# Transformer layer with retention, sparse attention, squared-ReLU MLP and embedding gate

A Trainium2 kernel in Tile, and a series of changes to it. Each change is traced through the code, then its result is given.

The kernel works on 512 tokens of width 1024 under `tc.manual_schedule()`; `run` walks a list of `Item`s and for each one splits its weight pieces, issues its matmuls and runs its post. Most products are three matmuls over rounded high and low halves (`mm3`), with weights streamed through the tags `raw` (3 slots), `hi` and `lo` (4 each). Work passed to `defer` is emitted after the matmuls of the next item that has `pe` and a cost above 0.25. PSUM is shared through `bank`, with two slots for `s` and `t` and one for `d` and `v`. The MLP up projection (`UpPair`, `ups`) forms a two-by-two block product from seven products per pair, summed in the banks `a`, `b` and `c`.

## The inputs

The reference program's inputs, by name, type and shape:

~~~text
x: float32 [1, 512, 1024]
p: float32 [1, 1, 512, 256]
positions: int32 [1, 512]
norm_mix_g: float32 [1, 1024]
w_in: float32 [1, 1024, 7984]
ret_gn_g: float32 [1, 2048]
w_ret_o: float32 [1, 2048, 1024]
cmp_pe_k: float32 [1, 32, 64]
cmp_k_w1: float32 [1, 2048, 256]
cmp_k_w2: float32 [1, 256, 64]
cmp_pe_v: float32 [1, 32, 64]
cmp_v_w1: float32 [1, 2048, 256]
cmp_v_w2: float32 [1, 256, 64]
w_nsa_o: float32 [1, 1024, 1024]
w_merge_gate: float32 [1, 1024, 2048]
w_out: float32 [1, 1024, 1024]
norm_mlp_g: float32 [1, 1024]
w_mlp_up: float32 [1, 1024, 4096]
w_mlp_down: float32 [1, 4096, 1024]
norm_ple_g: float32 [1, 1024]
w_ple_gate: float32 [1, 1024, 1024]
w_ple_proj: float32 [1, 256, 1024]
norm_final_g: float32 [1024]
~~~

## The kernel

This version passes the check below. Parts that the changes do not touch are left out, as marked.

~~~python
from contextlib import ExitStack
import numpy as np
import concourse.bass as bass
import concourse.tile as tile
from concourse import mybir
F32 = mybir.dt.float32
F32R = mybir.dt.float32r
I32 = mybir.dt.int32
AF = mybir.ActivationFunctionType
ALU = mybir.AluOpType
AX = mybir.AxisListType
PSUM = bass.MemoryType.PSUM
P = 128
S = 512
D = 1024
KT = D // P
NH = 8
NQ = 4
EPS = 1e-6
NEG = -1e30
GELU_C = 0.7978845608028654
MAGIC = 1.5 * 2.0**23
MAGIC_HI = 1.5 * 2.0**33
# ... lines 24 to 26 left out
HALF_SHUFFLE = [(j + 16) % 32 for j in range(32)]
C_ID, C_CADD, C_C01 = 0, 128, 256
C_INVR, C_SGNR, C_INVN, C_SGNN = 288, 289, 291, 292
C_COLS = 294
G_MIX, G_MLP, G_PLE, G_GN = 0, 8, 16, 24
class Piece:
# ... lines 33 to 43 left out
    def parts(self, c0=0, c1=None):
        return [(self, i) for i in range(c0 // self.width, -(-(c1 or self.n) // self.width))] if self.width else [(self, 0)]
    def cols(self, c0, c1):
        i = c0 // self.width
        c = slice(c0 - i * self.width, c1 - i * self.width)
        return self.hi[i][:, c], self.lo[i][:, c]
class Item:
    def __init__(self, cost, pe=None, post=None, parts=(), look=None, apart=False, eager=False):
        self.cost, self.pe, self.post, self.parts = cost, pe, post, tuple(parts)
        self.apart = apart
# ... lines 54 to 72 left out
def arrange(ops, rings):
# ... lines 74 to 78 left out
    while ops:
        best = None
        for i, op in enumerate(ops):
# ... lines 82 to 89 left out
            for tag in op.take:
                k = len(ring[tag]) - rings[tag]
                if k >= 0:
# ... lines 93 to 95 left out
                    t = max(t, ring[tag][k])
            if ok and (best is None or (t, op.prio) < best[:2]):
                best = t, op.prio, i
        t, _, i = best
        op = ops.pop(i)
        op.end = free[op.eng] = t + op.cost
        for tag in op.take:
            slot[tag, op] = len(ring[tag])
            ring[tag].append(None)
        for tag, taker in op.give:
            ring[tag][slot[tag, taker]] = op.end + lag[op.eng]
        out.append(op)
    return out
def layer_kernel(tc: tile.TileContext, a: dict, out: bass.AP):
    with ExitStack() as ctx:
        _layer_kernel(ctx, tc, a, out)
def _layer_kernel(ctx, tc, a, out):
    nc = tc.nc
    pe, act, dve, pool, sp = nc.tensor, nc.scalar, nc.vector, nc.gpsimd, nc.sync
    ctx.enter_context(tc.manual_schedule())
    open_pools = {}
    P_ = {}
    def open_(name, **kw):
        g = tc.tile_pool(name=name, reuse_waits="tile", **kw)
# ... lines 120 to 122 left out
    def close(*names):
        for n in names:
            open_pools.pop(n).__exit__(None, None, None)
# ... lines 126 to 130 left out
    def bank(tag, shape=(P, S)):
        return psp.tile(list(shape), F32, tag=tag, name="ps_" + tag, bufs={"s": 2, "t": 2}.get(tag, 1))
    psp.tile([P, 2 * S], F32, tag="s", name="ps_s", bufs=2)
# ... lines 134 to 136 left out
    def issue(p):
        if p.keep:
            if p.raw is None:
                p.raw = P_[p.keep].tile([P, p.n], F32, name=f"raw_{p.keep}_{p.mark}")
                p.load(sp)
        elif p.raw is None:
            assert pieces_[issued[0]] is p
            issued[0] += 1
            p.raw = wp.tile([P, p.n], F32, tag="raw", name="raw", bufs=3)
            p.load(sp)
    def split(n, low=True, eng=dve):
        split_part(*order[n], low, eng)
    def part_tile(p, i, c, tag):
        if p.keep:
            return P_[p.keep].tile([P, c.stop - c.start], F32R, name=f"{tag}_{p.keep}_{p.mark}_{i}")
        return wp.tile([P, c.stop - c.start], F32R, tag=tag, name=tag, bufs=4)
    def split_part(p, i, low=True, eng=dve):
        if not p.width and p.keep:
            return
        issue(p)
        if not p.width:
            return
        c = slice(i * p.width, min((i + 1) * p.width, p.n))
        if i not in p.hi:
            p.hi[i] = part_tile(p, i, c, "hi")
            act.activation(p.hi[i], p.raw[:, c], AF.Copy)
        if low and i not in p.lo:
            p.lo[i] = part_tile(p, i, c, "lo")
            eng.tensor_tensor(p.lo[i], p.raw[:, c], p.hi[i].bitcast(F32), op=ALU.subtract)
            if c.stop == p.n and not p.keep:
                used(p)
    def used(p):
        done.add(p)
        while issued[0] < len(pieces_) and (issued[0] < 3 or pieces_[issued[0] - 3] in done):
            issue(pieces_[issued[0]])
    def defer(fn):
        deferred.append(fn)
    def run(items):
        for it in items:
            order.extend(it.parts)
        for p, _ in order:
            if p not in pieces_ and not p.keep:
                pieces_.append(p)
        n = 0
        for it in items:
            for _ in it.parts:
                if not it.apart:
                    split(n)
                n += 1
            if it.pe:
                it.pe()
            for p, _ in it.parts:
                if not p.width and not p.keep:
                    used(p)
            if it.post and it.eager:
                it.post()
            ahead, j = it.look, n
            while ahead and j < len(order) and (order[j][0].raw is not None or order[j][0].keep):
                ahead -= bool(order[j][0].width)
                split(j, ahead > 0)
                j += 1
            if it.pe and it.cost > 0.25:
                for fn in [deferred.pop(0) for _ in range(len(deferred))]:
                    fn()
            if it.post and not it.eager:
                it.post()
    def mm3(ps, sh, sl, mh, ml, first, last, again=False):
        pe.matmul(ps, sh, mh, start=first, stop=False, skip_group_check=again)
        pe.matmul(ps, sh, ml, start=False, stop=False, skip_group_check=again)
        pe.matmul(ps, sl, mh, start=False, stop=last, skip_group_check=again)
    def dense(tag, pieces, xs, post, nsub=2, off=0):
        st = {}
        get, nk = xs
        mats = [(pieces[(k + off) // 8], (k + off) % 8 * P, k) for k in range(nk)]
        its, seen = [], set()
        for part in np.array_split(np.arange(nk), nsub):
            mine = [mats[i] for i in part]
            new = []
            for p, c, _ in mine:
                for q in p.parts(c, c + P):
                    if q not in seen:
                        seen.add(q)
                        new.append(q)
            def go(mine=mine):
                if "ps" not in st:
                    st["ps"] = bank(tag)
                x = get()
                for p, c, k in mine:
                    mm3(st["ps"], *p.cols(c, c + P), *x[k], k == 0, k == nk - 1)
            fin = (lambda: post(st["ps"])) if part[-1] == nk - 1 else None
            its.append(Item(0.65 * len(mine), go, fin, new))
        return its
    def rsqrt(v, n, tag, eng=dve):
        yi = sm.tile([P, n], I32, tag=tag + "y", name="rs_y")
        q = sm.tile([P, n], F32, tag=tag + "q", name="rs_q")
        r = sm.tile([P, n], F32, tag=tag + "r", name="rs_r")
        y = yi.bitcast(F32)
        dve.tensor_scalar(yi, v.bitcast(I32), -0.5, float(0x5F3759DF), op0=ALU.mult, op1=ALU.add)
        def then(o, x, c, op, z):
            if eng is pool:
                eng.tensor_single_scalar(x, x, c, op=op)
                eng.tensor_tensor(o, x, z, op=ALU.mult)
# ... lines 239 to 249 left out
    def parts(pool_, t, tag, name, late=False, **kw):
        hi = pool_.tile(list(t.shape), F32R, tag=tag + "h", name=name + "h", **kw)
        lo = pool_.tile(list(t.shape), F32R, tag=tag + "l", name=name + "l", **kw)
        act.activation(hi, t, AF.Copy)
        low = lambda: dve.tensor_tensor(lo, t, hi.bitcast(F32), op=ALU.subtract)
        if late:
            defer(low)
        else:
            low()
        return hi, lo
    T = {"blk": {}}
    cst = const.tile([P, C_COLS], F32, name="cst")
    gains = const.tile([P, 40], F32, name="gains")
    ident = cst[:, C_ID : C_ID + P]
    ident_r = const.tile([P, P], F32R, name="ident_r")
    mask_r = const.tile([P, 256], F32R, name="mask_r")
    ones = const.tile([P, 2], F32, name="ones")
    half_pi = const.tile([P, 1], F32, name="half_pi")
    gate = const.tile([P, NQ, 48], F32, name="gate")
    pp_dram = dram.tile([P, NQ, D], F32, name="pp_dram")
    w_up = a["w_mlp_up"].rearrange("(q i) k (j c) -> i j q k c", i=2, j=2)
    sums = {x: dram.tile([16, P, S], F32, name=f"sum_{x}") for x in ("s1", "s2", "s3", "s4")}
    def sum_steps(q):
        d = {x: t[q].rearrange("q k c -> (q k) c") for x, t in sums.items()}
        w = lambda i, j: w_up[i, j, q]
        t = {x: t[q] for x, t in sums.items()}
        todo = [("s1", w(1, 1), False), ("s3", w(0, 0), False), ("s1", w(1, 0), True), ("s3", w(1, 0), True), ("s2", w(0, 0), False), ("s2", t["s1"], True), ("s4", w(0, 1), False), ("s4", t["s2"], True)]
        return [lambda x=x, src=src, add_=add_: pool.dma_start(t[x], src, **(dict(accum_op=ALU.add, max_dma_last_dim=4 * S) if add_ else {})) for x, src, add_ in todo]
    def token_rstd(accs, tag, where="t"):
        def sums():
            ps = bank(where)
            for t in range(NQ):
                for i, acc in enumerate(accs):
                    pe.matmul(ps[:, 2 * t : 2 * t + 2], T[acc][:, t * P : (t + 1) * P], ones[:, 0:2], start=i == 0, stop=i == len(accs) - 1)
            T["ss"] = ps
        def after():
            v = sm.tile([P, NQ], F32, tag=tag + "v", name="v")
            dve.tensor_scalar(v, T["ss"][:, 0 : 2 * NQ].rearrange("p (t o) -> p t o", o=2)[:, :, 0], 1.0 / D, EPS, op0=ALU.mult, op1=ALU.add)
            T[tag] = rsqrt(v, NQ, tag)
        return Item(0.3, sums, after)
    def over_partitions(tag, dst, where="t"):
        def go():
            T["bc"] = bank(where)
            for t in range(NQ):
                pe.matmul(T["bc"][:, t * P : (t + 1) * P], T[tag][:, t : t + 1].broadcast_to([P, P]), ident, start=True, stop=True)
        return Item(0.9, go, lambda: act.activation(dst(), T["bc"], AF.Copy))
    items = []
    add = items.append
    def tables():
        H = S // 2
        def angles():
            ang, kk, kh = T["tb"] = [*(P_["n1"].tile([P, S], F32, name=f"tb{i}") for i in range(2)), P_["nx"].tile([P, S], F32, tag="nr1", name="tb2")]
# ... lines 302 to 306 left out
        def turns_():
            ang, kk, kh = T["tb"]
            dve.tensor_scalar_add(kh, kk, MAGIC_HI)
            dve.tensor_scalar_add(kh, kh, -MAGIC_HI)
            dve.tensor_tensor(kk, kk, kh, op=ALU.subtract)
        folds = [(c, x) for c in (TWO_PI_1, TWO_PI_2, TWO_PI_3) for x in (2, 1)]
        def folded(last):
            ang, kk, kh = T["tb"]
            for c, x in folds[3 * last : 3 * last + 3]:
# ... lines 316 to 319 left out
        def ends(n, name, cs, o):
# ... lines 321 to 328 left out
            if (name, o) == ("r", 1):
                act.activation(sm.tile([P, 1], F32, tag="tanh", name="tanh"), half_pi, AF.Tanh)
# ... lines 331 to 336 left out
    NV = 304
    w_nv = [Piece(a["w_nvg"][:, 3 * c : min(3 * c + 3, KT), :].rearrange("p k n -> p (k n)"), NV * min(3, KT - 3 * c), NV) for c in range(3)]
    def start():
        open_("oret", bufs=1)
        T["o_ret"] = P_["oret"].tile([P, KT, S], F32, name="o_ret")
        open_("kv", bufs=1)
        kv = P_["kv"]
        T["kc1"] = [kv.tile([P, 32 + 2 * S], F32R, name=f"kc1_{g}") for g in range(2)]
        T["kc2"] = [kv.tile([P, 32 + 2 * S], F32R, name=f"kc2_{g}") for g in range(2)]
        T["vcat"] = kv.tile([P, 2, 2, NQ, 128], F32R, name="vcat")
        T["vcmp"] = kv.tile([P, 2, 128], F32R, name="vcmp")
        hp = open_("h", bufs=1, side="right")
        T["h"] = [(hp.tile([P, S], F32R, name=f"h_hi{k}"), hp.tile([P, S], F32R, name=f"h_lo{k}")) for k in range(KT)]
        nx = open_("nx", bufs=1, side="right")
        T["cos_n"] = nx.tile([P, S], F32, name="cos_n")
        T["sin_n"] = nx.tile([P, S], F32, name="sin_n")
        ap = open_("a0", bufs=1, side="right")
        pT = ap.tile([P, 2, S], F32, name="pT")
        xT = T["xT"] = ap.tile([P, KT, S], F32, name="xT")
# ... lines 356 to 364 left out
        T["pos_i"] = nx.tile([P, S], I32, tag="nr2", name="pos_i")[:, 0 : S // 2]
# ... lines 366 to 372 left out
        T["acc"] = ap.tile([P, S], F32, name="acc")
        T["rb"] = ap.tile([P, S], F32, name="rb")
        for k in range(4):
            square_x(k)
        T["acc_b"] = ap.tile([P, S], F32, name="acc_b")
        pool.tensor_tensor(T["acc_b"], xT[:, KT - 2, :], xT[:, KT - 2, :], op=ALU.mult)
    def square_x(k):
        sq = T["acc"] if k == 0 else P_["a0"].tile([P, S], F32, tag="sq", name="sq", bufs=2)
# ... lines 381 to 384 left out
    for nh in range(2):
        for t in range(NQ):
            def go(nh=nh, t=t):
                w = w_pp[nh]
                T["pp"] = bank("dvss"[t])
                q = slice(t * P, (t + 1) * P)
                for k in range(2):
                    mm3(T["pp"], T["p"][k][0][:, q], T["p"][k][1][:, q], *w.cols(k * S, (k + 1) * S), k == 0, k == 1)
            def post(nh=nh, t=t):
                if (nh, t) == (1, 2):
                    make_h(0)
                if nh == 0 and t < 2:
                    for k in ((4, 5), (7,))[t]:
                        square_x(k)
                sb = P_["a0"].tile([P, S], F32, tag="pps", name="pp_sb", bufs=8)
                if nh == 0 and t % 2:
                    dve.tensor_scalar_mul(sb, T["pp"], 0.5)
                else:
                    act.activation(sb, T["pp"], AF.Copy, scale=0.5)
                sp.dma_start(pp_dram[:, t, nh * S : (nh + 1) * S], sb)
# ... lines 405 to 411 left out
    def make_h(k):
        if k < KT:
            t = T["ht", k] = P_["a0"].tile([P, S], F32, tag="ht", name="ht", bufs=3)
# ... lines 415 to 423 left out
    def rope_nsa(ps, scale=1.0, add=True):
        t1 = P_["nx"].tile([P, S], F32, tag="nr1", name="nr1")
        t2 = P_["nx"].tile([P, S], F32, tag="nr2", name="nr2")
# ... lines 427 to 444 left out
        def go(k=k):
            if k == 0:
                T["nv"] = [bank(x, (P, NV)) for x in ("d", "v", "s", "s")]
            w = w_nv[k // 3].cols(k % 3 * NV, (k % 3 + 1) * NV)
            for t in range(NQ):
                q = slice(t * P, (t + 1) * P)
                mm3(T["nv"][t], T["h"][k][0][:, q], T["h"][k][1][:, q], *w, k == 0, k == KT - 1)
        add(Item(1.5, go, post_nv if k == KT - 1 else None, w_nv[k // 3].parts(k % 3 * NV, (k % 3 + 1) * NV) if k > 1 else (), 2))
    def cmp_start():
        n1 = open_("n1", bufs=1)
        T["dup"] = [n1.tile([P, 2, S], F32, name=f"dup{i}") for i in range(2)]
        T["pes"] = n1.tile([P, 2, 16], F32, name="pes")
        T["w2"] = n1.tile([P, 2, 2, 128], F32, name="w2")
        sp.dma_start(T["pes"], a["cmp_pe"])
        sp.dma_start(T["w2"], a["cmp_w2"])
        T["mask"] = n1.tile([P, 256], F32, tag="gl1", name="mask")
# ... lines 461 to 471 left out
    def blocks(i, groups=(0, 1)):
        if 0 in groups:
            T["blk"][i] = P_["n1"].tile([P, 16, 64], F32, tag="blk", name="blk")
# ... lines 475 to 488 left out
    def post_kc(ps):
        t1 = rope_nsa(ps)
        defer(lambda: take_kc(t1))
# ... lines 492 to 497 left out
        def post(ps):
            t1 = rope_nsa(ps, 0.125)
            defer(lambda: take(t1))
# ... lines 501 to 516 left out
    def compress(i):
# ... lines 518 to 520 left out
        for c2 in range(2):
            def go(c2=c2):
                if c2 == 0:
                    st["pc"] = bank("st"[i])
                for c in (2 * c2, 2 * c2 + 1):
                    for j in range(4):
                        jj = 4 * c + j
                        r0 = 64 * (j % 2)
                        pe.matmul(st["pc"][r0 : r0 + 62, 0:256], T["blk"][i][:, jj, 0:62], w1[c].raw[:, j * 256 : (j + 1) * 256], start=jj < 2, stop=jj >= 14)
            def post(c2=c2):
                if i == 1:
                    load_cmp(0, 2 * c2)
                    load_cmp(0, 2 * c2 + 1)
                if c2 == 0:
                    return
                n1 = P_["n1"]
                pc = st["pcs"] = n1.tile([64, 256], F32, tag="pcs", name="pcs")
                act.activation(pc[0:62], st["pc"][64:126, 0:256], AF.Copy)
                dve.tensor_tensor(pc[0:62], pc[0:62], st["pc"][0:62, 0:256], op=ALU.add)
                pc = pc[0:62]
                sq = st["sq"] = n1.tile([64, 256], F32, tag="gl1", name="gl1")
                act.activation(sq[0:62], pc, AF.Square)
                dve.tensor_scalar(sq[0:62], sq[0:62], 0.044715, 1.0, op0=ALU.mult, op1=ALU.add)
                dve.tensor_tensor(sq[0:62], sq[0:62], pc, op=ALU.mult)
            its.append(Item(1.8, go, post, w1[2 * c2].parts() + w1[2 * c2 + 1].parts(), eager=True))
        def gelu():
            sq = st["sq"]
            gl = st["gl"] = P_["n1"].tile([64, 256], F32, tag="gl2", name="gl2")
# ... lines 549 to 555 left out
        def turned():
            st["ht"] = P_["n1"].tile([P, 2, 64], F32, tag="ht", name="ht")
# ... lines 558 to 587 left out
    def ret_start():
        open_("rt", bufs=1, side="right")
        rw = open_("rw", bufs=1, side="right")
        T["cos_r"] = rw.tile([P, S], F32, name="cos_r")
        T["sin_r"] = rw.tile([P, S], F32, name="sin_r")
    R = [dict() for _ in range(NH)]
    def rope_ret(h, which):
        def post(ps):
            rw = P_["rw"]
            t1 = rw.tile([P, S], F32, tag="t1", name="rope1")
            t2 = rw.tile([P, S], F32, tag="t2", name="rope2")
            cos, sin = T["cos_r"], T["sin_r"]
            dve.tensor_tensor(t1, ps, cos, op=ALU.mult)
            dve.tensor_tensor(t2[0:64], ps[64:128], sin[64:128], op=ALU.mult)
            dve.tensor_tensor(t2[64:128], ps[0:64], sin[0:64], op=ALU.mult)
            dve.tensor_tensor(t1, t1, t2, op=ALU.add)
            R[h][which] = parts(rw, t1, "r" + which, "r" + which, late=True)
        return post
    def head_dense(h):
        its = []
        def dec():
            R[h]["sil"] = P_["rw"].tile([P, 2, S], F32, tag="sil", name="sil", bufs=2)
        its.append(Item(0, dec))
        for e in range(2):
            def post_g(ps, e=e):
                th = P_["rw"].tile([P, S], F32, tag="t3", name="th")
# ... lines 614 to 617 left out
        def post_v():
            vh = P_["rw"].tile([P, NQ, 256], F32R, tag="vh", name="vh")
            vl = P_["rw"].tile([P, NQ, 256], F32R, tag="vl", name="vl")
# ... lines 621 to 628 left out
        for k2 in range(4):
            def go(k2=k2):
                if k2 == 0:
                    R[h]["pv"] = [bank("d", (P, 2, 256)), bank("v", (P, 2, 256))]
                if k2 == 2:
                    R[h]["dec"] = P_["rw"].tile([P, S], F32, tag="dec", name="dec")
                    sp.dma_start(R[h]["dec"], a["decay"][h])
                for t in range(NQ):
                    q = slice(t * P, (t + 1) * P)
                    for k in (2 * k2, 2 * k2 + 1):
                        w = wv[k // 4].cols(k % 4 * 256, (k % 4 + 1) * 256)
                        mm3(R[h]["pv"][t // 2][:, t % 2, :], T["h"][k][0][:, q], T["h"][k][1][:, q], *w, k == 0 and t % 2 == 0, k == KT - 1 and t % 2 == 1)
# ... lines 641 to 644 left out
    def head_core(h):
# ... lines 646 to 648 left out
        def inner(m2):
            def go():
                r["pi"] = [bank("t"), bank("t")]
                for i in range(2):
                    mb = 2 * m2 + i
                    c = slice(mb * P, (mb + 1) * P)
                    (qh, ql), (kh, kl) = r["q"], r["k"]
                    mm3(r["pi"][i][:, : S - mb * P], kh[:, c], kl[:, c], qh[:, mb * P :], ql[:, mb * P :], True, True)
            def post():
                for i in range(2):
                    mb = 2 * m2 + i
                    n = S - mb * P
                    t = P_["rw"].tile([P, S], F32, tag="t4", name="inn", bufs=2)
                    dve.tensor_tensor(t[:, :n], r["pi"][i][:, :n], r["dec"][:, :n], op=ALU.mult)
                    r["in"].append(parts(P_["rw"], t[:, :n], f"in{mb}", "in", late=True))
            return Item(0.8, go, post)
        its += [inner(0), inner(1)]
        def go():
            po = r["po"] = bank("s", (P, NQ, 256))
            vh, vl = r["v"]
            for nb in range(NQ):
                for mb in range(nb + 1):
                    ih, il = r["in"][mb]
                    c = slice((nb - mb) * P, (nb - mb + 1) * P)
                    mm3(po[:, nb, :], ih[:, c], il[:, c], vh[:, mb, :], vl[:, mb, :], mb == 0, mb == nb)
        def post():
            po = r["po"]
            mv = sm.tile([P, NQ, 2], F32, tag="mv", name="mv")
            bs = sm.tile([P, NQ, 6], F32, tag="bs", name="bs")
            for nb in range(NQ):
                dve.bn_stats(bs[:, nb, :], po[:, nb, :])
            for nb in range(NQ):
                dve.bn_aggr(mv[:, nb, :], bs[:, nb, :])
            ve = sm.tile([P, NQ], F32, tag="ve", name="ve")
            dve.tensor_scalar_add(ve, mv[:, :, 1], EPS)
            rs = rsqrt(ve, NQ, "gn", pool if h < NH - 1 else dve)
            on = r["on"] = P_["rw"].tile([P, NQ, 256], F32, tag="on", name="on")
            def normed():
                for nb in range(NQ):
                    dve.tensor_scalar(on[:, nb, :], po[:, nb, :], mv[:, nb, 0:1], rs[:, nb : nb + 1], op0=ALU.subtract, op1=ALU.mult)
            defer(normed)
# ... lines 690 to 695 left out
        def gated():
            r["ret"] = []
            for e in range(2):
                t = P_["rw"].tile([P, S], F32, tag="t4", name="gated", bufs=2)
                g = G_GN + 2 * h + e
                dve.scalar_tensor_tensor(t, r["pt"][:, e, :], gains[:, g : g + 1], r["sil"][:, e, :], op0=ALU.mult, op1=ALU.mult)
                hi = P_["rt"].tile([P, S], F32R, tag=f"rth{h % 2}{e}", name="rth")
                lo = P_["rt"].tile([P, S], F32R, tag=f"rtl{h % 2}{e}", name="rtl")
# ... lines 704 to 714 left out
                def post(ps, n=n):
                    o = T["o_ret"][:, n, :]
                    if pr == 0:
                        act.activation(o, ps, AF.Copy)
                    else:
                        dve.tensor_tensor(o, ps, o, op=ALU.add)
# ... lines 721 to 757 left out
    def q_rope(quad, pr, ps):
        st = {}
        def turn():
            st["t"], st["t2"] = rope_nsa(ps(), add=False)
        def both():
            pool.tensor_tensor(st["t"], st["t"], st["t2"], op=ALU.add)
        def hi():
            if pr == 0:
                q_cat[quad] = P_["q"].tile([P, 4, S], F32R, tag="q", name="qcat")
# ... lines 767 to 777 left out
        def post(ps):
            turn, both, hi, lo = q_rope(i // 2, i % 2, lambda: ps)
            turn()
            both()
            defer(lambda: (hi(), lo()))
# ... lines 783 to 787 left out
    def att_start():
        close("rt")
        nf = open_("nf", bufs=1, side="right")
        T["nsa"] = [nf.tile([P, 2, S], F32, name=f"nsa{i}") for i in range(4)]
        open_("th", bufs=3, side="right")
        open_("aw", bufs=1, side="right")
        T["pch"] = P_["aw"].tile([P, S], F32R, name="pch")
        act.activation(T["pch"][64:128], T["h"][0][0][64:128].bitcast(F32), AF.Copy, scale=0.0)
    add(Item(0, att_start))
    class Unit:
# ... lines 798 to 807 left out
        def begin(self):
            aw = P_["aw"]
            self.sc = aw.tile([P, 4, 32], F32, tag="sc", name="sc", bufs=4)
            self.nm = aw.tile([P, 4, 2], F32, tag="nm", name="nm", bufs=4)
            self.su = aw.tile([P, 4, 3], F32, tag="su", name="su", bufs=4)
            self.pr = aw.tile([P, 4, 2, self.nk], F32, tag=f"pr{self.qt}", name="pr")
# ... lines 814 to 833 left out
        def seen(self, j):
            return self.s[j][:, self.base : self.base + 256 * (self.qt + 1)].rearrange("p (b r j) -> p r b j", r=2, j=P)
# ... lines 836 to 851 left out
        def cmp_shift(self):
            cm = P_["aw"].tile([P, 4], F32, tag="cm", name="cm", bufs=2)
            dve.tensor_reduce(cm, self.sc, axis=AX.X, op=ALU.max)
            dve.tensor_tensor(self.sc, self.sc, cm.unsqueeze(2).broadcast_to([P, 4, 32]), op=ALU.subtract)
        def cmp_exp(self):
            act.activation(self.sc, self.sc, AF.Exp)
        def ratios(self):
            sc, su = self.sc, self.su
            dve.tensor_reduce(su[:, :, 0], sc, axis=AX.X, op=ALU.add)
            rr = self.rr = P_["aw"].tile([P, 4, 3], F32, tag="rr", name="rr", bufs=4)
# ... lines 862 to 877 left out
        def high_c(self):
            act.activation(T["pch"][0:32], self.ptc[0:32], AF.Copy)
        def low_c(self):
            dve.tensor_tensor(T["pch"][32:64], self.ptc[0:32], T["pch"][0:32].bitcast(F32), op=ALU.subtract)
# ... lines 882 to 889 left out
        def high(self, i):
            hi = P_["aw"].tile([P, S], F32R, tag="pth", name="pth", bufs=2)
            act.activation(hi, self.t[i], AF.Copy)
            self.pt[i] = [hi]
        def low(self, i):
            lo = P_["aw"].tile([P, S], F32R, tag="ptl", name="ptl", bufs=2)
# ... lines 896 to 903 left out
        def take_low(self):
            self.ol = P_["aw"].tile([64, S], F32, tag="ol", name="ol")
# ... lines 906 to 966 left out
    def gate_ret(n, prio):
        o = lambda: T["o_ret"][:, n, :]
        def post(op, ps, last, first):
            th = op("act", 0.48, lambda: act.activation(ps(), ps(), AF.Tanh, scale=0.5), [last])
            op("dve", 0.66, lambda: dve.scalar_tensor_tensor(o(), ps(), 1.0, o(), op0=ALU.add, op1=ALU.mult), [th], give=[("d", first)])
        return fill_ops(Piece(a["w_merge_gate"][n]), prio, post)
    th = {}
    def gate_nsa(n, prio):
        def tanh(ps):
            th[n] = P_["th"].tile([P, S], F32, tag="th", name="th")
            act.activation(th[n], ps(), AF.Tanh, scale=0.5)
        def post(op, ps, last, first):
            op("act", 0.48, lambda: tanh(ps), [last], give=[("d", first)])
        return fill_ops(Piece(a["w_merge_gate"][8 + n]), prio, post)
    q_done = {0: [], 1: [], 2: [], 3: []}
    q_taken = {}
    def q_fill(i, prio):
        quad, pr = i // 2, i % 2
        def post(op, ps, last, first):
            rope, both, hi, lo = q_rope(quad, pr, ps)
            r = op("dve", 2.0, rope, [last], take=["nr"], give=[("d", first)])
            x = op("pool", 1.25, both, [r])
            h = op("act", 1.04, hi, [x], take=["q"] * (pr == 0))
            if pr == 0:
                q_taken[quad] = h
            q_done[quad].append(op("pool", 2.46, lo, [h], give=[("nr", r)]))
# ... lines 993 to 1001 left out
    for i, u in enumerate(units):
        mine, s_, turned = u.ops(i, q_done[u.quad], turned)
        ops += mine
        scored.setdefault(u.quad, []).extend(s_)
    for quad, s_ in scored.items():
        ops.append(Op("dma", 0.0, None, s_, give=[("q", q_taken[quad])]))
    rings = {"s": 2, "t": 2, "v": 1, "d": 1, "pth": 2, "ptl": 2, "pch": 1, "ol": 1, "raw": 3, "hi": 4, "lo": 4, "nr": 1, "q": 2}
    rings.update({f"pr{qt}": 1 for qt in range(NQ)})
    ops = arrange(ops, rings)
    for i, op in enumerate(ops):
        if isinstance(op.fn, Item):
            op.fn.apart, op.fn.look, op.fn.cost = True, 0, 0
            add(op.fn)
        elif op.fn:
# ... lines 1016 to 1025 left out
    BANKS = ("d", "v", "t", "t", "s", "s")
    turn_ = [2]
    def next_bank():
        turn_[0] += 1
        return BANKS[turn_[0] % len(BANKS)]
# ... lines 1031 to 1034 left out
    def gate_items(n):
        def post(ps):
            th[n] = P_["mw"].tile([P, S], F32, tag="th", name="th", bufs=3 + 2)
            act.activation(th[n], ps, AF.Tanh, scale=0.5)
        return dense(next_bank(), [Piece(a["w_merge_gate"][8 + n])], hs, post)
    def merge_items(n):
        def post_m(ps):
            t = P_["mw"].tile([P, S], F32, tag="t", name="mt")
            dve.scalar_tensor_tensor(t, th[n], 1.0, ps, op0=ALU.add, op1=ALU.mult)
            dve.tensor_tensor(t, t, T["o_ret"][:, n, :], op=ALU.add)
            hi = P_["mp"].tile([P, S], F32R, name=f"m_hi{n}")
            lo = P_["mp"].tile([P, S], F32R, name=f"m_lo{n}")
            act.activation(hi, t, AF.Copy, scale=0.5)
            dve.scalar_tensor_tensor(lo, t, 0.5, hi.bitcast(F32), op0=ALU.mult, op1=ALU.subtract)
            ms.append((hi, lo))
        return dense(next_bank(), [Piece(a["w_nsa_o"][n])], (lambda: T["nsa_p"], KT), post_m)
    for q, it in enumerate(gate_items(3) + gate_items(3 + 1)):
        items += [it, Item(0, None, lambda q=q: nsa_parts(q))]
    for n in range(KT):
        items += merge_items(n)
        if n + 3 + 2 < KT:
            items += gate_items(n + 3 + 2)
    def out_start():
        close("mw", "np", "th", "nf", "nx", "h")
        xp = open_("xp", bufs=1, side="right")
        T["x1"] = [xp.tile([P, S], F32, name=f"x1_{n}") for n in range(KT)]
        T["rb2"] = xp.tile([P, S], F32, name="rb2")
        T["gt"] = {}
        for k in range(KT // 2):
            for i in range(4):
                T["gt"][i, k] = [xp.tile([P, S], F32R, tag=f"gt{x}{i}{k}", name="gt") for x in "hl"]
# ... lines 1066 to 1069 left out
    SEVEN = ("x00", "x10", "x11", "t1", "t2", "t3", "t4")
    def seventh(x, k):
        i = SEVEN.index(x)
        hi, lo = T["gt"][i // 2, k]
        c = slice(i % 2 * (S // 2), i % 2 * (S // 2) + S // 2)
        return hi[:, c], lo[:, c]
    def taken(x, k, v, sign=1.0):
        hi, lo = seventh(x, k)
        act.activation(hi, v, AF.Copy, scale=sign)
        if sign == 1.0:
            defer(lambda: dve.tensor_tensor(lo, v, hi.bitcast(F32), op=ALU.subtract))
        else:
            defer(lambda: dve.scalar_tensor_tensor(lo, v, sign, hi.bitcast(F32), op0=ALU.mult, op1=ALU.subtract))
    def combined(n, g):
        x = T["x1"][n]
        H = S // 2
        k = n % 4
        if n < 4:
            t = T["gf32"][k] = P_["gp"].tile([P, S], F32, name=f"gf{k}")
            act.activation(t, x, AF.Copy, scale=gains[:, g + n : g + n + 1])
            taken("x00", k, t[:, :H])
            def differ():
                d = T["gd", k] = P_["gp"].tile([P, H], F32, name=f"gd{k}")
                dve.tensor_tensor(d, t[:, :H], t[:, H:], op=ALU.subtract)
                taken("t1", k, d)
            differ()
            return
        t = P_["ew"].tile([P, S], F32, tag="t1", name="gf")
        act.activation(t, x, AF.Copy, scale=gains[:, g + n : g + n + 1])
        t0, d = T["gf32"][k], T["gd", k]
        taken("x10", k, t[:, :H])
        taken("x11", k, t[:, H:])
        dve.tensor_tensor(d, d, t[:, H:], op=ALU.add)
        taken("t2", k, d, -1.0)
        dve.tensor_tensor(t0[:, H:], t[:, H:], t0[:, H:], op=ALU.subtract)
        taken("t3", k, t0[:, H:])
        dve.tensor_tensor(t0[:, :H], d, t[:, :H], op=ALU.subtract)
        taken("t4", k, t0[:, :H])
    def gained(n, g, acc, seven=False):
        x = T["x1"][n]
        if seven:
            combined(n, g)
        else:
            hi, lo = T["gx"][n]
            gc = gains[:, g + n : g + n + 1]
            act.activation(hi, x, AF.Copy, scale=gc)
            dve.scalar_tensor_tensor(lo, x, gc, hi.bitcast(F32), op0=ALU.mult, op1=ALU.subtract)
        if n == 0:
            T[acc] = P_["ew"].tile([P, S], F32, tag="acc", name="acc")
            act.activation(T[acc], x, AF.Square)
        else:
            sq = P_["ew"].tile([P, S], F32, tag="sq", name="sq")
            act.activation(sq, x, AF.Square)
            dve.tensor_tensor(T[acc], T[acc], sq, op=ALU.add)
    for n in range(KT):
        def load_x(n=n):
            T["xs", n] = P_["ew"].tile([P, S], F32, tag="xs", name="xs")
            sp.dma_start(T["xs", n], a["xT"][:, n, :])
        def post_x(ps, n=n):
            dve.tensor_tensor(T["x1"][n], ps, T["xs", n], op=ALU.add)
            gained(n, G_MLP, "acc1", True)
        add(Item(0, load_x))
        items += dense(next_bank(), [Piece(a["w_out"][n])], (lambda: ms, KT), post_x)
    hid = {}
    H = S // 2
    class UpPair:
        def __init__(self, q):
            self.q = q
            self.w = {"m1": w_up[0, 0, q], "m2": w_up[0, 1, q], "p4": w_up[1, 1, q], "p5": sums["s1"][q], "p6": sums["s2"][q], "p7": sums["s3"][q], "p3": sums["s4"][q]}
        def product(self, name, piece, col):
            ps_, x, first = {"p5": ("b", "t1", True), "m1": ("a", "x00", True), "m2": ("c", "x10", True), "p6": ("a", "t2", False), "p3": ("b", "x11", False),
                             "p7": ("a", "t3", False), "p4": ("a", "t4", False)}[name]
            def go():
                if first:
                    tag = {"a": "dv"[self.q % 2], "b": "t", "c": "s"}[ps_]
                    setattr(self, ps_, bank(tag, (P, H)))
                ps = getattr(self, ps_)
                for k in range(4):
                    mm3(ps, *piece.cols(col + k * P, col + k * P + P), *seventh(x, k), first and k == 0, k == 3, not first)
            return Item(1.4, go, getattr(self, "after_" + name, None), piece.parts(col, col + S))
        def after_p5(self):
            self.s5 = P_["ew"].tile([P, H], F32, tag="sq", name="s5")
            act.activation(self.s5, self.b, AF.Copy)
        def after_m1(self):
            self.s = P_["ew"].tile([P, S], F32, tag="xs", name="s12")
            act.activation(self.s[:, :H], self.a, AF.Copy)
        def after_m2(self):
            self.r0 = P_["ew"].tile([P, S], F32, tag="t1", name="r0")
            dve.tensor_tensor(self.r0[:, :H], self.c, self.s[:, :H], op=ALU.add)
        def after_p6(self):
            act.activation(self.s[:, H:], self.a, AF.Copy)
# ... lines 1161 to 1163 left out
        def after_p7(self):
            self.r1 = P_["ew"].tile([P, S], F32, tag="acc", name="r1")
# ... lines 1166 to 1169 left out
        def squares(self, i, t):
            n = 2 * (self.q % 8) + i
            hi = P_["hid"].tile([P, S], F32R, tag=f"hh{n}", name="hh")
            lo = P_["hid"].tile([P, S], F32R, tag=f"hl{n}", name="hl")
            dve.scalar_tensor_tensor(t, t, 0.0, t, op0=ALU.min if i else ALU.max, op1=ALU.mult)
            act.activation(hi, t, AF.Copy)
            defer(lambda: dve.tensor_tensor(lo, t, hi.bitcast(F32), op=ALU.subtract))
            hid[self.q // 8, n] = hi, lo
    def ups(hf):
        qs = [UpPair(8 * hf + i) for i in range(8)]
        order_ = [("p5", 0), ("m1", 0), ("p5", 1), ("m1", 1), ("m2", 0)]
        for i in range(6):
            order_ += [("p6", i)] + [("m1", i + 1)] * (i > 0) + [("p3", i), ("p7", i), ("p5", i + 2), ("m2", i + 1), ("p4", i)]
        order_ += [("p6", 6), ("m1", 7), ("p3", 6), ("m2", 7), ("p7", 6), ("p6", 7), ("p4", 6), ("p7", 7), ("p3", 7), ("p4", 7)]
        assert len(order_) == 56
        out_ = []
        for i in range(0, 56, 2):
            pc = Piece([qs[q].w[x] for x, q in order_[i : i + 2]])
            out_ += [qs[q].product(x, pc, c * S) for c, (x, q) in enumerate(order_[i : i + 2])]
        return out_
    def down(hf, n):
        def post(ps):
            x = T["x1"][n]
            t = P_["ew"].tile([P, S], F32, tag="t1", name="dn")
            dve.tensor_tensor(t, ps, T["rb2"], op=ALU.mult)
            dve.tensor_tensor(x, x, t, op=ALU.add)
            if hf == 1:
                if n == 0:
                    T["gx"] = [tuple(P_["xp"].tile([P, S], F32R, tag=f"gt{x}{i % 4}{i // 4}", name="gx") for x in "hl") for i in range(KT)]
                gained(n, G_PLE, "acc2")
        ps_ = [Piece(a["w_mlp_down"][hf, n, c]) for c in range(2)]
        return dense(("d", "v", "s", "s")[n % 4], ps_, (lambda: [hid[hf, i] for i in range(16)], 16), post, 4)
    def over_squared():
        it = over_partitions("n1", lambda: T["rb2"], "s")
        it.post = lambda: act.activation(T["rb2"], T["bc"], AF.Square)
        return it
    def mlp_start():
        close("gp", "mp", "oret")
        fp = open_("fp", bufs=1)
        T["gf"] = fp.tile([P, D], F32, name="gf")
        T["ss2"] = fp.tile([P, NQ, 3], F32, name="ss2")
        open_("hid", bufs=1)
    def load_pp():
        xp = P_["xp"]
        free = [f"gt{x}{i}{k}" for k in (2, 3) for i in range(4) for x in "hl"]
        T["x2"] = [xp.tile([P, S], F32R, tag=free[i], name="x2t").bitcast(F32) for i in range(8)]
        T["pp8"] = [xp.tile([P, S], F32R, tag=free[8 + i], name="ppx").bitcast(F32) for i in range(8)]
# ... lines 1217 to 1224 left out
        return T["pp8"][2 * t + i][:, c0 - i * S : c1 - i * S]
    add(Item(0, mlp_start))
    u0 = ups(0)
    items += u0[:8] + [token_rstd(("acc1",), "n1", "s")] + u0[8:16] + [over_squared()] + u0[16:]
    items += sum((down(0, n) for n in range(KT)), [])
    items += ups(1)
    dn = [down(1, n) for n in range(KT)]
    items += dn[0] + [Item(0, load_pp)] + sum(dn[1:], [])
    def ple_start():
        close("hid")
# ... lines 1235 to 1240 left out
        def go():
            T["xt"] = bank("t")
            for k in range(4):
                pe.transpose(T["xt"][:, k * P : (k + 1) * P], T["x1"][4 * f2 + k][:, t * P : (t + 1) * P], ident)
        return Item(0.44, go, lambda: dve.tensor_tensor(x2(t, f.start, f.stop), T["xt"], pp(t, f.start, f.stop), op=ALU.add))
    def rhalf():
        T["rh"] = sm.tile([P, NQ], F32, tag="rh", name="rh")
        dve.tensor_scalar_mul(T["rh"], T["n2"], 0.5)
    pw = {}
    def finish(t, c0, c1, ps, col, gained_=True):
# ... lines 1251 to 1253 left out
        def gate_():
            st["th"] = P_["ew"].tile([P, S], F32, tag="t1", name="pth")
# ... lines 1256 to 1260 left out
        def square():
            sq = P_["ew"].tile([P, S], F32, tag="sq", name="sq")
            act.activation(sq[:, : c1 - c0], x(), AF.Square, accum_out=T["ss2"][:, t, col : col + 1])
            if gained_:
                pool.tensor_tensor(x(), x(), T["gf"][:, f], op=ALU.mult)
        return gate_, take, square
    def deliver(t, cols):
        st = {}
        def factors():
            ss = T["ss2"][:, t, :]
            v = sm.tile([P, 1], F32, tag="fv", name="fv")
            dve.tensor_scalar(v, ss[:, 0:1], 1.0 / D, EPS, op0=ALU.mult, op1=ALU.add)
            for c in range(1, cols):
                dve.scalar_tensor_tensor(v, ss[:, c : c + 1], 1.0 / D, v, op0=ALU.mult, op1=ALU.add)
            st["r"] = rsqrt(v, 1, "fn")
        def scaled():
            r = st["r"]
            o = P_["fw"].tile([P, D], F32, tag="o", name="o", bufs=4)
            rows = slice(t * P, (t + 1) * P)
            act.activation(o[:, 0:S], x2(t, 0, S), AF.Copy, scale=r[:, 0:1])
            (act if cols == 3 else sp).dma_start(out[rows, 0:S], o[:, 0:S])
            if cols == 3:
                c = S + S // 2
                dve.tensor_scalar_mul(o[:, S:c], x2(t, S, c), r[:, 0:1])
# ... lines 1285 to 1290 left out
    def ple(nh, t, k, ps, c0=0, c1=S):
        kk = k % 2
        w = w_pg[nh][k // 2].cols(kk * S + c0, kk * S + c1)
        mm3(ps[:, : c1 - c0], T["gx"][k][0][:, t * P : (t + 1) * P], T["gx"][k][1][:, t * P : (t + 1) * P], *w, k == 0, k == KT - 1)
    first = []
    for k in range(KT):
        for t in range(NQ):
            def go(k=k, t=t):
                if k == t == 0:
                    for i, x in enumerate(("d", "v", "s", "s")):
                        pw[0, i] = bank(x)
                ple(0, t, k, pw[0, t])
            first.append(Item(0.65, go, None, [(w_pg[0][k // 2], k % 2)] if t == 0 else ()))
            if k > 1 and t % 2:
                first.append(Item(0.0, None, lambda i=2 * (k - 2) + t // 2: split_part(w_pg[1][i // 2], i % 2, True, pool)) if 2 * (k - 2) + t // 2 < 8 else Item(0))
    turns = [turn_x(t, f2) for f2 in range(2) for t in range(NQ)]
    items += weave(first[:16], turns[:4])
    items += [token_rstd(("acc2",), "n2"), Item(0, None, rhalf)]
    items += weave(first[16:], turns[4:])
    behind = []
    f_ = [finish(t, 0, S, lambda t=t: pw[0, t], 0) for t in range(NQ)]
# ... lines 1312 to 1316 left out
    for t in range(NQ):
        for c0, c1 in ([(0, S)] if t < NQ - 1 else [(0, S // 2), (S // 2, S)]):
            for k2 in range(4):
                def go(t=t, c0=c0, c1=c1, k2=k2):
                    if k2 == 0:
                        pw[1, t, c0] = bank(next(banks))
                    for k in (2 * k2, 2 * k2 + 1):
                        ple(1, t, k, pw[1, t, c0], c0, c1)
# ... lines 1325 to 1328 left out
            gate_, take, square = finish(t, S + c0, S + c1, lambda t=t, c0=c0, n=c1 - c0: pw[1, t, c0][:, :n], 1 + (c0 > 0), c0 == 0)
            if t == NQ - 1 and c0 == 0:
                behind.extend([gate_, take])
                held = square
# ... lines 1333 to 1340 left out
def _tiles(w):
    k, n = w.shape
    return w.reshape(k // D, KT, P, n // P, P).transpose(0, 3, 2, 1, 4).reshape(k // D, n // P, P, KT * P)
def _wide(w, n, kt):
    k, m = w.shape
    return w.reshape(k // (P * kt), kt, P, m // n, n).transpose(3, 0, 2, 1, 4).reshape(m // n, k // (P * kt), P, kt * n)
# ... lines 1347 to 1369 left out
def layout(x, p, positions, norm_mix_g, w_in, ret_gn_g, w_ret_o, cmp_pe_k, cmp_k_w1, cmp_k_w2, cmp_pe_v, cmp_v_w1, cmp_v_w2,
# ... lines 1371 to 1376 left out
    def rot(v):
        return v.reshape(D, -1, 64)[:, :, perm].reshape(D, -1)
    def cols(v):
        return v.reshape(-1, P).T
    def w1(v, pm):
        return v.reshape(16, 2, 64, 256)[:, :, pm, :].reshape(16, P, 256).reshape(4, 4, P, 256).transpose(0, 2, 1, 3).reshape(4, P, 1024)
    def pe_(v, pm):
        return v.reshape(16, 2, 64)[:, :, pm].reshape(16, P).T
    def w2(v):
        return np.concatenate([v, v], 1).reshape(2, P, P).transpose(1, 0, 2)
# ... lines 1387 to 1414 left out
def kernel(**inputs):
# ... lines 1416 to 1419 left out
    for name, v in layout(**{k: np.asarray(v) for k, v in inputs.items()}).items():
        v = np.ascontiguousarray(v)
        arrays[f"in_{name}_dram"] = v
        aps[name] = nc.dram_tensor(f"in_{name}_dram", v.shape, mybir.dt.from_np(v.dtype), kind="ExternalInput").ap()
    out = nc.dram_tensor("out_0_dram", (S, D), F32, kind="ExternalOutput").ap()
# ... lines 1425 to 1429 left out
~~~

## The check

Each version is built for the chip and then run in the instruction-level simulator with its race detector on. The run must end, and the outputs must be finite and agree with the reference within bounds. A version can fail by a data race (a PSUM bank conflict among them), a semaphore race, a deadlock, NaN or inf, wrong values, a read of memory that it has not written, or a refusal by the build. The simulator fills memory that was never written with NaN and refuses most reads of bytes that still belong to an earlier tile. Tile gives a tile its slot at its first write; tiles of one tag take their slots in the order in which the code first writes them, while other ready work may be reordered; a deadlock over slots is found when the kernel is built.

## Change 1, to the kernel above

~~~diff
--- before.py
+++ after.py
@@ -1099,12 +1099,14 @@
         t0, d = T["gf32"][k], T["gd", k]
         taken("x10", k, t[:, :H])
         taken("x11", k, t[:, H:])
-        dve.tensor_tensor(d, d, t[:, H:], op=ALU.add)
-        taken("t2", k, d, -1.0)
-        dve.tensor_tensor(t0[:, H:], t[:, H:], t0[:, H:], op=ALU.subtract)
-        taken("t3", k, t0[:, H:])
-        dve.tensor_tensor(t0[:, :H], d, t[:, :H], op=ALU.subtract)
-        taken("t4", k, t0[:, :H])
+        pool.tensor_tensor(d, d, t[:, H:], op=ALU.add)
+        pool.tensor_tensor(t0[:, H:], t[:, H:], t0[:, H:], op=ALU.subtract)
+        pool.tensor_tensor(t0[:, :H], d, t[:, :H], op=ALU.subtract)
+        def rest():
+            taken("t2", k, d, -1.0)
+            taken("t3", k, t0[:, H:])
+            taken("t4", k, t0[:, :H])
+        defer(rest)
     def gained(n, g, acc, seven=False):
         x = T["x1"][n]
         if seven:
@@ -1139,6 +1141,7 @@
         def product(self, name, piece, col):
             ps_, x, first = {"p5": ("b", "t1", True), "m1": ("a", "x00", True), "m2": ("c", "x10", True), "p6": ("a", "t2", False), "p3": ("b", "x11", False),
                              "p7": ("a", "t3", False), "p4": ("a", "t4", False)}[name]
+            end = {"m1": True, "p5": True}.get(name, True)
             def go():
                 if first:
                     tag = {"a": "dv"[self.q % 2], "b": "t", "c": "s"}[ps_]
~~~

The change moves three subtractions and additions of `combined` from the vector engine to `pool` and defers the `t2`, `t3` and `t4` splits through `rest`. Two things are to be checked: whether the `lo` halves that `taken` defers from inside `rest` are written before the products that read them, and whether `d` and `t0` stay readable past `close("gp", ...)` in `mlp_start`.

`run` flushes only in items with `it.pe and it.cost > 0.25`, and it pops the whole list before calling anything, so a function deferred during a flush waits for the next one. For `n == 7` the last `w_out` post defers `rest`. `Item(0, mlp_start)` has cost 0 and flushes nothing. `u0[0]`, a `p5`, runs `rest`; `u0[1]`, an `m1`, writes its three `lo` halves. These two products read `t1` and `x00`, filled for `n < 4`. The first readers of `t2`, `t3` and `t4` are `u0[5]`, `u0[7]` and `u0[10]`, so each half is written first.

`d` and `t0` for `k == 3` took their slots when `n == 3` wrote them, and a release waits for all accessors, including those in `u0[0]` and `u0[1]`. `mlp_start` names `T["gf"]` and `T["ss2"]` and opens `hid` but writes nothing there, and a slot is given at the first write. The posts of `u0[0]` to `u0[4]`, `after_p5`, `after_m1` and `after_m2`, write `ew` tiles only. No new tile takes `gp` bytes before the last read.

Verdict: it passes the check.

Result: the version passed the check.

## Change 2, on top of change 1

~~~diff
--- before.py
+++ after.py
@@ -1129,7 +1129,7 @@
             sp.dma_start(T["xs", n], a["xT"][:, n, :])
         def post_x(ps, n=n):
             dve.tensor_tensor(T["x1"][n], ps, T["xs", n], op=ALU.add)
-            gained(n, G_MLP, "acc1", True)
+            defer(lambda: gained(n, G_MLP, "acc1", True))
         add(Item(0, load_x))
         items += dense(next_bank(), [Piece(a["w_out"][n])], (lambda: ms, KT), post_x)
     hid = {}
@@ -1141,7 +1141,6 @@
         def product(self, name, piece, col):
             ps_, x, first = {"p5": ("b", "t1", True), "m1": ("a", "x00", True), "m2": ("c", "x10", True), "p6": ("a", "t2", False), "p3": ("b", "x11", False),
                              "p7": ("a", "t3", False), "p4": ("a", "t4", False)}[name]
-            end = {"m1": True, "p5": True}.get(name, True)
             def go():
                 if first:
                     tag = {"a": "dv"[self.q % 2], "b": "t", "c": "s"}[ps_]
~~~

The change defers the call of `gained` in `post_x` to a later item's flush and removes the unused local `end`. Two things are to be checked: whether the last deferred `gained` may still read and write the `gp` tiles after `mlp_start` closes that pool, and whether all halves in `T["gt"]` and the sum `T["acc1"]` are written before the items that read them.

`post_x` of `n == 7` appends `gained`; `Item(0, mlp_start)` closes `gp` at cost 0 without a flush, and `u0[0]` then calls it. There `combined` rewrites `d` and `t0` of `k == 3`. `rest` reads them in `u0[1]`, and its `lo` halves read them in `u0[2]`. Both tiles took their slots in the first `w_out` item of `n == 4`, which runs `gained` of `n == 3`, and a release waits for every accessor. `mlp_start` writes no tile of `fp` or `hid`, and the posts of `u0[0]` to `u0[4]` write only `ew` tiles. The late reads and writes therefore meet their own bytes.

For `n < 4` the high halves of `x00` and `t1` come in the first `w_out` item of `n + 1`, the low ones in its second, before `u0[0]` and `u0[1]` read them. For `n == 7`, `x10` and `x11` are complete in `u0[1]` and read in `u0[4]` and `u0[6]`. `t2`, `t3` and `t4` are complete in `u0[2]` and read from `u0[5]` on. The eighth term of `T["acc1"]` is added in `u0[0]`, and `token_rstd` follows `u0[7]`.

Verdict: it passes the check.

Result: the version passed the check.

## Change 3, on top of change 2

~~~diff
--- before.py
+++ after.py
@@ -1202,7 +1202,7 @@
         ps_ = [Piece(a["w_mlp_down"][hf, n, c]) for c in range(2)]
         return dense(("d", "v", "s", "s")[n % 4], ps_, (lambda: [hid[hf, i] for i in range(16)], 16), post, 4)
     def over_squared():
-        it = over_partitions("n1", lambda: T["rb2"], "s")
+        it = over_partitions("n1", lambda: T["rb2"])
         it.post = lambda: act.activation(T["rb2"], T["bc"], AF.Square)
         return it
     def mlp_start():
@@ -1227,7 +1227,7 @@
         return T["pp8"][2 * t + i][:, c0 - i * S : c1 - i * S]
     add(Item(0, mlp_start))
     u0 = ups(0)
-    items += u0[:8] + [token_rstd(("acc1",), "n1", "s")] + u0[8:16] + [over_squared()] + u0[16:]
+    items += u0[:8] + [token_rstd(("acc1",), "n1")] + u0[8:16] + [over_squared()] + u0[16:]
     items += sum((down(0, n) for n in range(KT)), [])
     items += ups(1)
     dn = [down(1, n) for n in range(KT)]
~~~

The change moves the PSUM tiles of `token_rstd` and `over_squared` in the first `ups` pass from tag `s` to tag `t`. Two things are to be checked: whether a slot of `t` is free for `T["bc"]` given the `b` tiles still awaiting `p3` after `u0[8:16]`, and whether `T["ss"]` gets and releases its slot without blocking the next `p5`.

`bank` gives tag `t` two slots, and each `p5` opens its pair's `b` there. That `b` must live until the pair's `p3`, which accumulates into it. Counting through `order_`, `p5` of pairs 2 and 3 are `u0[8]` and `u0[15]`, while their `p3` are `u0[20]` and `u0[27]`. Pair 1 closes with `p3` at `u0[13]`. After `u0[8:16]` the two slots are held by the `b` of pair 2 and of pair 3, so none is left for `T["bc"]`.

`tc.manual_schedule()` keeps the written order, and `over_squared` stands before `u0[16:]`. The first matmul of `over_partitions` waits for a slot of `t`; a slot comes free only after `p3` of pair 2 at `u0[20]`; that product stands behind the waiting matmul on the tensor engine. The circle closes with two of two slots held.

`T["ss"]` is opened after `u0[7]`. `p3` of pair 0 was `u0[6]`, so only the `b` of pair 1 is live. `after` reads `T["ss"]` once, and its slot then serves `p5` of pair 2. That place holds, and the build deadlocks at `T["bc"]`.

Verdict: it deadlocks.

Result: the version deadlocked.

~~~text
DeadlockException: Deadlock detected!
Tile ps_t_9059 (needed by I-9060, InstMatmult from kernel.py::294) is waiting for a slot of tag 't' of pool 'psp' (bufs=2); all of that tag's slots are held by ps_t_8892, ps_t_9037.
Tile raw_9098 (needed by I-9099, InstDMACopy from kernel.py::41) is waiting for a slot of tag 'raw' (without tag= or offset=, a tile's tag is its name) of pool 'wp' (bufs=3); all of that tag's slots are held by raw_8968, raw_9008, raw_9052.
If the tiles on a line above must be live at the same time, raise bufs= for their tag or give some of them another tag.
  line 1427, in kernel: with tile.TileContext(nc) as tc:
~~~

## Change 4, to the kernel above

~~~diff
--- before.py
+++ after.py
@@ -200,10 +200,10 @@
                     fn()
             if it.post and not it.eager:
                 it.post()
-    def mm3(ps, sh, sl, mh, ml, first, last, again=False):
-        pe.matmul(ps, sh, mh, start=first, stop=False, skip_group_check=again)
-        pe.matmul(ps, sh, ml, start=False, stop=False, skip_group_check=again)
-        pe.matmul(ps, sl, mh, start=False, stop=last, skip_group_check=again)
+    def mm3(ps, sh, sl, mh, ml, first, last):
+        pe.matmul(ps, sh, mh, start=first, stop=False)
+        pe.matmul(ps, sh, ml, start=False, stop=False)
+        pe.matmul(ps, sl, mh, start=False, stop=last)
     def dense(tag, pieces, xs, post, nsub=2, off=0):
         st = {}
         get, nk = xs
@@ -1139,13 +1139,14 @@
         def product(self, name, piece, col):
             ps_, x, first = {"p5": ("b", "t1", True), "m1": ("a", "x00", True), "m2": ("c", "x10", True), "p6": ("a", "t2", False), "p3": ("b", "x11", False),
                              "p7": ("a", "t3", False), "p4": ("a", "t4", False)}[name]
+            end = {"m1": True, "p5": True}.get(name, True)
             def go():
                 if first:
                     tag = {"a": "dv"[self.q % 2], "b": "t", "c": "s"}[ps_]
                     setattr(self, ps_, bank(tag, (P, H)))
                 ps = getattr(self, ps_)
                 for k in range(4):
-                    mm3(ps, *piece.cols(col + k * P, col + k * P + P), *seventh(x, k), first and k == 0, k == 3, not first)
+                    mm3(ps, *piece.cols(col + k * P, col + k * P + P), *seventh(x, k), first and k == 0, end and k == 3)
             return Item(1.4, go, getattr(self, "after_" + name, None), piece.parts(col, col + S))
         def after_p5(self):
             self.s5 = P_["ew"].tile([P, H], F32, tag="sq", name="s5")
@@ -1177,10 +1178,12 @@
             hid[self.q // 8, n] = hi, lo
     def ups(hf):
         qs = [UpPair(8 * hf + i) for i in range(8)]
-        order_ = [("p5", 0), ("m1", 0), ("p5", 1), ("m1", 1), ("m2", 0)]
-        for i in range(6):
-            order_ += [("p6", i)] + [("m1", i + 1)] * (i > 0) + [("p3", i), ("p7", i), ("p5", i + 2), ("m2", i + 1), ("p4", i)]
-        order_ += [("p6", 6), ("m1", 7), ("p3", 6), ("m2", 7), ("p7", 6), ("p6", 7), ("p4", 6), ("p7", 7), ("p3", 7), ("p4", 7)]
+        order_ = [("p5", 0), ("m1", 0), ("p5", 1), ("m1", 1)]
+        for i in range(8):
+            order_ += [("m2", i), ("p6", i)] + [("p4", i - 1)] * (i > 0) + [("p3", i), ("p7", i)]
+            if i + 2 < 8:
+                order_ += [("p5", i + 2), ("m1", i + 2)]
+        order_.append(("p4", 7))
         assert len(order_) == 56
         out_ = []
         for i in range(0, 56, 2):
~~~

The change removes `skip_group_check` from `mm3`, passes `end and k == 3` as stop, and reorders the products in `ups`. Two things are to be checked: whether each `m1` finds its `d` or `v` bank released by the `p4` of the pair two before it, and whether `p6`, `p7`, `p4` and `p3` may accumulate after an earlier stop without `skip_group_check`.

`a` is opened by `m1` with the tag `"dv"[self.q % 2]`, so pairs 0 and 2 both use `d`, and `bank` gives `d` one slot through `.get(tag, 1)`. `p6`, `p7` and `p4` accumulate into the same `a`. The new `order_` runs `p5` 0, `m1` 0, `p5` 1, `m1` 1, then `m2` 0, `p6` 0, `p3` 0, `p7` 0, `p5` 2, `m1` 2. `p4` 0 comes only in the next round, after `m2` 1 and `p6` 1: index 12, against index 9 for `m1` 2.

Under `tc.manual_schedule()` the tensor engine keeps this order. The first matmul of `m1` 2 waits for the single `d` slot; pair 0's `a` holds it until `p4` 0; `p4` 0 stands three products behind the waiting matmul. The circle is closed.

At the other place `end` is `True` for all seven names, so stop stays `k == 3`, and start is unchanged. The Trainium skill's PSUM page says that `last_mm` has no observable effect and that a matmul without `first_mm` adds where the bit is set, so a chip would continue these sums. Dropping the argument frees no bank, and the deadlock is found at the build, before any product is simulated.

Verdict: it deadlocks.

Result: the version deadlocked.

~~~text
DeadlockException: Deadlock detected!
Tile ps_d_8911 (needed by I-8912, InstMatmult from kernel.py::204) is waiting for a slot of tag 'd' of pool 'psp' (bufs=1); all of that tag's slots are held by ps_d_8728.
Tile raw_8966 (needed by I-8967, InstDMACopy from kernel.py::41) is waiting for a slot of tag 'raw' (without tag= or offset=, a tile's tag is its name) of pool 'wp' (bufs=3); all of that tag's slots are held by raw_8824, raw_8865, raw_8926.
If the tiles on a line above must be live at the same time, raise bufs= for their tag or give some of them another tag.
  line 1428, in kernel: with tile.TileContext(nc) as tc:
~~~

## Change 5, to the kernel above

~~~diff
--- before.py
+++ after.py
@@ -1127,7 +1127,7 @@
             sp.dma_start(T["xs", n], a["xT"][:, n, :])
         def post_x(ps, n=n):
             dve.tensor_tensor(T["x1"][n], ps, T["xs", n], op=ALU.add)
-            gained(n, G_MLP, "acc1", True)
+            defer(lambda: gained(n, G_MLP, "acc1", True))
         add(Item(0, load_x))
         items += dense(next_bank(), [Piece(a["w_out"][n])], (lambda: ms, KT), post_x)
     hid = {}
@@ -1139,13 +1139,14 @@
         def product(self, name, piece, col):
             ps_, x, first = {"p5": ("b", "t1", True), "m1": ("a", "x00", True), "m2": ("c", "x10", True), "p6": ("a", "t2", False), "p3": ("b", "x11", False),
                              "p7": ("a", "t3", False), "p4": ("a", "t4", False)}[name]
+            end = {"m1": True, "p5": True}.get(name, True)
             def go():
                 if first:
                     tag = {"a": "dv"[self.q % 2], "b": "t", "c": "s"}[ps_]
                     setattr(self, ps_, bank(tag, (P, H)))
                 ps = getattr(self, ps_)
                 for k in range(4):
-                    mm3(ps, *piece.cols(col + k * P, col + k * P + P), *seventh(x, k), first and k == 0, k == 3, not first)
+                    mm3(ps, *piece.cols(col + k * P, col + k * P + P), *seventh(x, k), first and k == 0, end and k == 3)
             return Item(1.4, go, getattr(self, "after_" + name, None), piece.parts(col, col + S))
         def after_p5(self):
             self.s5 = P_["ew"].tile([P, H], F32, tag="sq", name="s5")
@@ -1177,10 +1178,12 @@
             hid[self.q // 8, n] = hi, lo
     def ups(hf):
         qs = [UpPair(8 * hf + i) for i in range(8)]
-        order_ = [("p5", 0), ("m1", 0), ("p5", 1), ("m1", 1), ("m2", 0)]
-        for i in range(6):
-            order_ += [("p6", i)] + [("m1", i + 1)] * (i > 0) + [("p3", i), ("p7", i), ("p5", i + 2), ("m2", i + 1), ("p4", i)]
-        order_ += [("p6", 6), ("m1", 7), ("p3", 6), ("m2", 7), ("p7", 6), ("p6", 7), ("p4", 6), ("p7", 7), ("p3", 7), ("p4", 7)]
+        order_ = [("p5", 0), ("m1", 0), ("p5", 1), ("m1", 1)]
+        for i in range(8):
+            order_ += [("m2", i), ("p6", i)] + [("p4", i - 1)] * (i > 0) + [("p3", i), ("p7", i)]
+            if i + 2 < 8:
+                order_ += [("p5", i + 2), ("m1", i + 2)]
+        order_.append(("p4", 7))
         assert len(order_) == 56
         out_ = []
         for i in range(0, 56, 2):
~~~

The change defers `gained` in `post_x`, stops passing `not first` to `mm3`, and reorders the products in `ups`. Two things are to be checked: whether `m1` of pair `i + 2` can take its `d` or `v` bank where `order_` places it relative to `p4` of pair `i`, and whether products that continue a stopped group are accepted without `skip_group_check`.

In the new loop of `ups`, round `i` issues `m2`, `p6`, `p4` of pair `i - 1`, `p3` and `p7`, then `p5` and `m1` of pair `i + 2`. For `i < 6`, `p4` of pair `i` thus falls into round `i + 1`, after `m1` of pair `i + 2`. For `i == 0` that is index 12 against index 9. Both pairs take `a` from `"dv"[self.q % 2]`, here `d`, which `bank` gives one slot. `p4` 0 still has to add into the old `a`, so that slot cannot be released. `m1` 2 waits for the slot, and `tc.manual_schedule()` keeps `p4` 0 behind `m1` 2 on the tensor engine. Neither can proceed.

The continuing products pass start `False` and, since `end` is always `True`, the same stop at `k == 3`. By the Trainium skill's PSUM page they would add where the bits are set, and `last_mm` changes nothing, so a chip is not harmed by the missing argument. It moves no slot either.

The deferred `gained` of `n == 7` runs in `u0[0]`, its low halves in `u0[1]`, ahead of `m2` 0 at `u0[4]`. What remains is the deadlock over `d`, found when the kernel is built.

Verdict: it deadlocks.

Result: the version deadlocked.

~~~text
DeadlockException: Deadlock detected!
Tile ps_d_8911 (needed by I-8912, InstMatmult from kernel.py::204) is waiting for a slot of tag 'd' of pool 'psp' (bufs=1); all of that tag's slots are held by ps_d_8723.
Tile raw_8966 (needed by I-8967, InstDMACopy from kernel.py::41) is waiting for a slot of tag 'raw' (without tag= or offset=, a tile's tag is its name) of pool 'wp' (bufs=3); all of that tag's slots are held by raw_8824, raw_8865, raw_8926.
If the tiles on a line above must be live at the same time, raise bufs= for their tag or give some of them another tag.
  line 1428, in kernel: with tile.TileContext(nc) as tc:
~~~

## Change 6, on top of change 2

~~~diff
--- before.py
+++ after.py
@@ -1179,10 +1179,12 @@
             hid[self.q // 8, n] = hi, lo
     def ups(hf):
         qs = [UpPair(8 * hf + i) for i in range(8)]
-        order_ = [("p5", 0), ("m1", 0), ("p5", 1), ("m1", 1), ("m2", 0)]
-        for i in range(6):
-            order_ += [("p6", i)] + [("m1", i + 1)] * (i > 0) + [("p3", i), ("p7", i), ("p5", i + 2), ("m2", i + 1), ("p4", i)]
-        order_ += [("p6", 6), ("m1", 7), ("p3", 6), ("m2", 7), ("p7", 6), ("p6", 7), ("p4", 6), ("p7", 7), ("p3", 7), ("p4", 7)]
+        order_ = [("p5", 0), ("m1", 0), ("p5", 1), ("m1", 1)]
+        for i in range(8):
+            order_ += [("m2", i), ("p6", i)] + [("p4", i - 1)] * (i > 0) + [("p3", i), ("p7", i)]
+            if i + 2 < 8:
+                order_ += [("p5", i + 2), ("m1", i + 2)]
+        order_.append(("p4", 7))
         assert len(order_) == 56
         out_ = []
         for i in range(0, 56, 2):
~~~

The change reorders the products in `ups`, issuing `m1` of pair `i + 2` after `p7` of pair `i` and `p4` of pair `i` in the next round. Two things are to be checked: whether the single `d` or `v` bank is released before that `m1` first writes it, and whether the `xs` slots of `ew` suffice for the `self.s` tiles live together.

The first nine products are the same as in the version it starts from: `p5` 0, `m1` 0, `p5` 1, `m1` 1, `m2` 0, `p6` 0, `p3` 0, `p7` 0, `p5` 2. The tenth is now `m1` 2. `go` opens a new `a` for it with the tag `"dv"[self.q % 2]`, which is `d` for pairs 0 and 2, and `bank` gives `d` one slot. Pair 0's `a` sits there since `m1` 0, and its last product, `p4` 0, is at index 12, behind `m1` 2, `m2` 1 and `p6` 1.

So the first matmul of `m1` 2 needs the slot, the slot needs `p4` 0, and `p4` 0 needs the tensor engine to get past `m1` 2, since `tc.manual_schedule()` keeps the written order. One of one slot is held, and the circle has no way out.

The `xs` tiles `self.s` are opened by `after_m1`. Up to the break only those of pairs 0 and 1 exist, opened at the same indices 1 and 3 as before. The third would follow `m1` 2, which never starts, so `xs` is not what blocks. The build ends in a deadlock on `d`.

Verdict: it deadlocks.

Result: the version deadlocked.

~~~text
DeadlockException: Deadlock detected!
Tile ps_d_8911 (needed by I-8912, InstMatmult from kernel.py::204) is waiting for a slot of tag 'd' of pool 'psp' (bufs=1); all of that tag's slots are held by ps_d_8720.
Tile raw_8966 (needed by I-8967, InstDMACopy from kernel.py::41) is waiting for a slot of tag 'raw' (without tag= or offset=, a tile's tag is its name) of pool 'wp' (bufs=3); all of that tag's slots are held by raw_8824, raw_8865, raw_8926.
If the tiles on a line above must be live at the same time, raise bufs= for their tag or give some of them another tag.
  line 1429, in kernel: with tile.TileContext(nc) as tc:
~~~
